# A change to a kernel

A Trainium2 kernel in raw Bass. Each change is traced through the code before it is run; then its result is given, and at the end why.

## The inputs

From the reference program:

~~~python
D_MODEL = 1024
BATCH = 1
SEQ = 512
DEPTH = 1
N_META = 16
GRID_W = 64
NA_WIN_ROWS = 8
NA_WIN_COLS = 16
NA_HEADS = 8
NA_HEAD_DIM = 64
NA_WIDTH = NA_HEADS * NA_HEAD_DIM
GLA_HEADS = 4
GLA_DK = 64
GLA_DV = 128
GLA_KW = GLA_HEADS * GLA_DK
GLA_VW = GLA_HEADS * GLA_DV
GLA_GATE_RANK = 16
GLA_GATE_TAU = 16.0
GLA_CHUNK = 64
MIX_WIDTH = NA_WIDTH + GLA_VW
IN_COLS = 3 * NA_WIDTH + 2 * GLA_KW + 2 * GLA_VW + 2 * GLA_GATE_RANK
D_FF = 2816
CONV_W = 3
RMS_EPS = 1e-6
N_HEADS = 8
HEAD_DIM = 64
ATTN_WIDTH = N_HEADS * HEAD_DIM
IDX_HEADS = 8
IDX_DIM = 64
TOPK_MAX = 256
Q_BLOCK = 128
CONV_CH = 512
CONV_WIDTH = 31
D_FF_2 = -(-8 * D_MODEL // (3 * 256)) * 256
N_MOD = 6
EPS = 1e-6
_drawn_inputs = setup_inputs
def setup_inputs(seed=0):
    out = dict(first_inputs(seed))
    for name, value in second_inputs(seed + 1).items():
        if name != "x":
            out[name + "_2"] = value
    return out
def setup_inputs(seed=0):
    import zlib
    import numpy as np
    out = dict(_drawn_inputs(seed))
    spreads = {}
    factors = {'ffn_conv_b': 3.201,
     'norm_mix_g_2': 8.0,
     'b_dw_2': 23.913,
     'conv_ln_g_2': 37.753,
     'conv_ln_b_2': 39.032,
     'norm_ffn_g_2': 8.0,
     'b_ada_2': 4.335,
     'norm_final_g_2': 7.697}
    for name, (base, spread) in spreads.items():
        noise = np.random.default_rng([zlib.crc32(name.encode()), seed]).standard_normal(out[name].shape)
        drawn = base * np.exp(spread * noise) if base else spread * noise
        out[name] = __import__('jax').numpy.asarray(drawn.astype(out[name].dtype))
    for name, factor in factors.items():
        out[name] = (out[name] * factor).astype(out[name].dtype)
    return out
~~~

## The kernel

This version passes the check below. Parts that the changes do not touch are left out, as marked.

~~~python
import numpy as np
import concourse.bass as bass
from concourse import mybir
from contextlib import ExitStack
F32 = mybir.dt.float32
F32R = mybir.dt.float32r
I32 = mybir.dt.int32
ALU = mybir.AluOpType
ACT = mybir.ActivationFunctionType
AX = mybir.AxisListType
P = 128
D = 1024
KD = D // P
SEQ = 512
META = 16
T = META + SEQ
EPS = 1e-6
GRID_W, GRID_R = 64, 8
NA_H, DH = 8, 64
GLA_H, DK, DV, CHUNK = 4, 64, 128, 64
NCHUNK = SEQ // CHUNK + 1
RANK = 16
ZW = 2 * RANK
DFF = 2816
JF = DFF // P
CONVF = 3
CONV_CH, CONV_W = 512, 31
NMOD = 6
UROW = 576
FT0 = 12
FT = T - FT0
TOPK = 128
TAKEN = -3e38
RING = 4
BLK = 8
ADA_RING = 5
ADA_EARLY = 40
VECS = [("mix_pre", 8), ("na_gain", 4), ("gate_bias", 4), ("gla_gain", 1), ("mix_post", 8),
        ("ffn_pre", 8), ("cw", 44 * CONVF), ("cb", 44), ("ffn_post", 8),
        ("mix2", 8), ("w_dw", 4 * CONV_W), ("b_dw", 4), ("ln_g", 4), ("ln_b", 4), ("ffn2", 8),
        ("b_ada", 48), ("final", 8), ("c", 8), ("eps", 1)]
VCOL = {}
_at = 0
for _n, _w in VECS:
    VCOL[_n] = _at
    _at += _w
NVEC = _at
UNITS = [("z", 1), ("q_gl", 2), ("k_gl", 2), ("v_gl", 4), ("mixed", 16), ("w_o", 8), ("ffn_in", 2 * JF), ("ffn_out", 24),
         ("u2", 8), ("qi2", 4), ("ki2", 1), ("q2", 4), ("k2", 4), ("v2", 4),
         ("ga2", 8), ("gb2", 8), ("proj2", 8), ("out2", 8), ("ffn_in2", 2 * JF), ("ffn_out2", 24)]
U0 = {}
_at = 0
for _n, _w in UNITS:
    U0[_n] = _at
    _at += _w
NUNIT = _at
T0 = {}
_at = 0
for _n, _w in UNITS:
    T0[_n] = _at
    _at += {"ffn_out": 8, "ffn_out2": 0, "proj2": 16, "out2": 0}.get(_n, _w)
# ... lines 62 to 68 stand in the diff
def na_places(a):
    c0, W = na_window(a)
    body, meta = (META, 0) if a < 2 else (0, 8 * W)
    bias = (0, 272, 288, 688)[a]
    return c0, W, body, meta, bias
def na_window(a):
    lo, hi = max(0, 16 * (a - 1)), min(GRID_W, 16 * (a + 2))
    return lo, hi - lo
def chunk_place(c):
    if c == 0:
        return 4, 0, META, 0
    return (c - 1) // 2, CHUNK * ((c - 1) % 2), CHUNK, META + CHUNK * (c - 1)
def conv_order():
    order = [(0, k) for k in range(14)]
    for j in range(3):
        first = [(j, k) for k in range(14, CONV_W)]
        second = [(j + 1, k) for k in range(14)]
        for i, op in enumerate(first):
            order.append(op)
            if i < len(second):
                order.append(second[i])
    return order + [(3, k) for k in range(14, CONV_W)]
def ada_by(j):
    return min(ADA_EARLY, ADA_RING + 5 * j // 3)
def gate_pieces(st):
    share = [4, 5] * 4 + [2, 2, 2, 2, 2, 2, 2, 2] + [3, 3, 2]
    first = 4 + sum(share[:st])
    return list(range(first, first + share[st]))
def build(nc, wstream, ada, hT, vecs, consts, masks, scanm, bias, up, out):
    ctx = ExitStack()
    with ctx:
        def sb(name, shape, at, dt=F32):
            return nc.alloc_sbuf_tensor_at(name, shape, dt, offset=at)
        class Signals(dict):
            def __missing__(self, name):
                self[name] = ctx.enter_context(nc.semaphore(name))
                return self[name]
        s = Signals()
        at = 16512
        h = sb("h", [P, KD, T], at); at += KD * T * 4
        U_AT = at
        uhi = sb("uhi", [P, KD, UROW], at, F32R)[:, :, 0:T]; at += KD * UROW * 4
        ulo = sb("ulo", [P, KD, UROW], at, F32R)[:, :, 0:T]; at += KD * UROW * 4
        xhi = sb("xhi", [P, KD, SEQ], U_AT + 512, F32R)
        xlo = sb("xlo", [P, KD, SEQ], U_AT + 512 + KD * SEQ * 4, F32R)
        raw = sb("raw", [P, RING, BLK * P], at)
        wlo = sb("wlo", [P, RING, BLK * P], at, F32R); at += RING * BLK * P * 4
        whi = sb("whi", [P, RING, BLK * P], at, F32R); at += RING * BLK * P * 4
        vec = sb("vec", [P, NVEC], at); at += -(-4 * NVEC // 64) * 64
        ident = sb("ident", [P, P], at); at += 512
        ones = sb("ones", [P, P], at); at += 512
        small = sb("small", [P, 160], at); at += 640
        A0 = -(-at // 64) * 64
        def arena(offset):
            return A0 + offset
        def v(name, k=0, n=1):
            return vec[:, VCOL[name] + k:VCOL[name] + k + n]
        csilu = small[:, 0:8]
        mod = small[:, 8:56]
        gm2 = small[:, 56:64]
        gf2 = small[:, 64:72]
# ... lines 130 to 347 left out
        def _(pe):
# ... lines 349 to 498 left out
            def piece(x):
                i, r = x // 4, x % 4
                n, t = U0["mixed"] + i, T0["mixed"] + i
                if r == 0:
                    unit_ready(n)
                    pe.wait_ge(s["evac_done"], t if i else t - 1)
                ins = product(G[:, 0], n % RING, [(k, k) for k in (2 * r, 2 * r + 1)], uhi, ulo, 0, T,
                              first=(r == 0), last=(r == 3), halves=None if MIXED[i][0] == "g" else ROWS4)
                if r == 3:
                    ins.then_inc(s["unit_used"], 1)
# ... lines 509 to 513 left out
            for x in range(4):
                piece(x)
# ... lines 516 to 518 left out
            for i in range(5):
# ... lines 520 to 522 left out
                if i < 4:
                    piece(4 + i)
            pe.wait_ge(s["kend_done"], 4)
            for i in range(5):
# ... lines 527 to 530 left out
                piece(8 + i)
            for i in range(NCHUNK - 1):
# ... lines 533 to 545 left out
                piece(13 + i)
# ... lines 547 to 579 left out
            piece(21)
            for i in range(5):
# ... lines 582 to 584 left out
                piece(22 + i)
            piece(27)
# ... lines 587 to 611 left out
                    pe.wait_ge(s["na_s"], st)
                else:
                    pe.wait_ge(s["gln_done"], 4)
                first = 8 * c0 + (META if a >= 2 else 0)
                for par in range(2):
                    last = pe.matmul(B4[:, par, 0:8 * W + META], qna[par * DH:(par + 1) * DH, hp, META + P * a:META + P * (a + 1)],
                                     kna[par * DH:(par + 1) * DH, hp, first:first + 8 * W + META], start=True, stop=True)
                last.then_inc(s["na_s_ps"], 1)
            def na_transposes(st):
                c0, W, body, meta, _bias = na_places(st % 4)
                nb = W // 16
                turned_free(st)
                pe.wait_ge(s["vna_done"], 1 + sum(st >= x for x in (5, 9, 13)))
                if st >= 12:
                    pe.wait_ge(s["meta_s_read"], 1)
                if st >= 13:
                    pe.wait_ge(s["meta_pt"], 1)
                for par in range(2):
                    pe.wait_ge(s["na_p"], 2 * st + par + 1)
                    for b in range(nb):
                        pe.transpose(B4[:, 2 + par, b * P:(b + 1) * P],
                                     sc[:, st % 3, par, body + b * P:body + (b + 1) * P], ident[:, :])
                    pe.transpose(B4[0:META, 2 + par, nb * P:(nb + 1) * P], sc[:, st % 3, par, meta:meta + META], ident[:, :])\
                        .then_inc(s["na_t_ps"], 1)
            def na_values(st):
                hp, a = st // 4, st % 4
                c0, W = na_window(a)
                nb = W // 16
                if a == 0 and hp >= 1:
                    pe.wait_ge(s["na_rb"], hp)
                if a == 0 and hp >= 2:
                    pe.wait_ge(s["na_div"], hp - 1)
                if st == 0:
                    pe.wait_ge(s["gln_done"], 3)
                pe.wait_ge(s["vna_done"], hp + 1)
                pe.wait_ge(s["na_pt0"], st + 1)
                pe.wait_ge(s["na_pt1"], st + 1)
                for b in range(nb + 1):
                    n, tile = (P, c0 // 16 + b) if b < nb else (META, 4)
                    for par in range(2):
                        hh = 2 * hp + par
                        last = pe.matmul(G[par * DH:(par + 1) * DH, 1, hp % 2, a * P:(a + 1) * P],
                                         vna[0:n, tile, hh * DH:(hh + 1) * DH], pt[0:n, st % 2, par, b * P:(b + 1) * P],
                                         start=(b == 0), stop=(b == nb))
                last.then_inc(s["na_o_ps"], 1)
            def na_factors(hp):
                pe.wait_ge(s["na_rinv"], hp + 1)
                if hp >= 1:
                    pe.wait_ge(s["na_div"], hp)
                for a in range(4):
                    last = pe.transpose(G[:, 1, (hp + 1) % 2, a * P:(a + 1) * P],
                                        rbn[:, 2 * a:2 * a + 2, :].rearrange("p a d -> p (a d)"), ident[:, :])
                last.then_inc(s["na_r_ps"], 1)
            def meta_turn():
                pe.wait_ge(s["na_o_scaled"], 1)
                for f in range(4):
                    last = pe.transpose(G[:, 0, 1, f * META:(f + 1) * META], metok[:, f * P:(f + 1) * P], ident[0:META, 0:META])
                last.then_inc(s["na_turned"], 1)
            pe.wait_ge(s["gln_done"], 2)
            values_by_token(0)
            for st in range(18):
# ... lines 673 to 687 stand in the diff
                if st in (5, 9, 13):
                    turned_free(st)
                    values_by_token((st - 1) // 4)
                if st == 12:
                    turned_free(st)
                    for par in range(2):
                        for hp in range(4):
                            last = pe.matmul(B4[0:META, 2 + par, hp * META:(hp + 1) * META],
                                             qna[par * DH:(par + 1) * DH, hp, 0:META],
                                             kna[par * DH:(par + 1) * DH, hp, 0:META], start=True, stop=True)
                    last.then_inc(s["meta_s_ps"], 1)
                if st == 13:
                    pe.wait_ge(s["meta_e"], 1)
                    for hh in range(NA_H):
                        last = pe.transpose(B4[0:META, 3, P + hh * META:P + (hh + 1) * META],
                                            msc[:, hh * META:(hh + 1) * META], ident[0:META, 0:META])
                    last.then_inc(s["meta_t_ps"], 1)
                if st == 14:
                    pe.wait_ge(s["meta_pt"], 1)
                    pe.wait_ge(s["evac_done"], T0["w_o"])
                    for hh in range(NA_H):
                        i = 4 * (hh % 2) + hh // 2
                        last = pe.matmul(G[0:META, 0, 0, hh * DH:(hh + 1) * DH], mpt[:, i * META:(i + 1) * META],
                                         vna[0:META, 4, hh * DH:(hh + 1) * DH], start=True, stop=True)
                    last.then_inc(s["meta_o_ps"], 1)
                if st == 16:
                    meta_turn()
            W2 = U0["w_o"]
            def mixed_blocks(x, blocks, first, last):
                for i, k in enumerate(blocks):
                    split_ready("mix", k - 4 if k >= 4 else k + 4)
                    ins = product(G[:, 1 - x], (W2 + x) % RING, [(k, k)], uhi, ulo, FT0, FT,
                                  first=(first and i == 0), last=(last and i == len(blocks) - 1))
                return ins
            unit_ready(W2 + 1)
            pe.wait_ge(s["meta_kept"], 1)
            mixed_blocks(1, (4, 5, 6, 7), True, False)
            pe.wait_ge(s["na_s"], 16)
            pe.wait_ge(s["na_acc"], 3)
            for x in range(2):
                pe.matmul(B4[:, x, 0:T // 2], ones[:, :], accn[:, x * (T // 2):(x + 1) * (T // 2)], start=True, stop=False)
            pe.wait_ge(s["na_sq"], 4)
            pe.matmul(B4[:, 0, META:T // 2], ones[:, :], sqn[:, 1, META:T // 2], start=False, stop=True)
            pe.matmul(B4[:, 1, 0:T // 2], ones[:, :], sqn[:, 1, T // 2:T], start=False, stop=True).then_inc(s["na_ss"], 1)
            unit_ready(W2)
            pe.wait_ge(s["na_div"], 4)
            mixed_blocks(0, (4, 5, 6, 7), True, False)
            for k in range(4):
                for x in range(2):
                    last = mixed_blocks(x, (k,), False, k == 3)
                    if k == 3:
                        last.then_inc(s["unit_used"], 1)
            for i in range(2, 7):
                fm_tile(U0["w_o"] + i, T0["w_o"] + i, FT0, FT, order=GLA_FIRST)
            n, t, hw = U0["w_o"] + 7, T0["w_o"] + 7, FT // 2
            unit_ready(n)
            tile_free(t)
            product(G[:, t % 2, 0:1], n % RING, [(k, k) for k in GLA_FIRST], uhi, ulo, FT0, hw).then_inc(s["tile_half"], 1)
            product(G[:, t % 2, 1:2], n % RING, [(k, k) for k in GLA_FIRST[:4]], uhi, ulo, FT0 + hw, hw, last=False)
            sum_half("mix_post", 0)
            product(G[:, t % 2, 1:2], n % RING, [(k, k) for k in GLA_FIRST[4:]], uhi, ulo, FT0 + hw, hw, first=False)\
# ... lines 749 to 890 left out
                    pe.wait_ge(s["ln_added"], 6)
                    pe.matmul(G[:, 0, 1, :], ones[:, :], lnt[:, 0, :], start=True, stop=True).then_inc(s["ln_ps"], 1)
            def gate_piece(x):
                quarter(*(("ga2", x // 4) if x < 32 else ("gb2", x // 4 - 8)), x % 4)
            def scores2(r):
                b, m = r // 4, r % 4
                if r >= 1:
                    pe.wait_ge(s["s2_read"], 2 * r)
                else:
                    pe.wait_ge(s["idx_acc"], 24)
                    pe.wait_ge(s["evac_done"], T0["k2"] + 4)
                for par in range(2):
                    last = pe.matmul(B4[:, par, 0:P * (b + 1)], q2[par * 64:(par + 1) * 64, m, P * b:P * (b + 1)],
                                     k2[par * 64:(par + 1) * 64, m, 0:P * (b + 1)], start=True, stop=True)
                last.then_inc(s["s2_ps"], 1)
            def transposes2(r):
                b = r // 4
                for par in range(2):
                    pe.wait_ge(s["p2_done"], 2 * r + par + 1)
                    if r >= 1:
                        pe.wait_ge(s["pt2_done"], 2 * r + par - 1)
                    for c in range(b + 1):
                        last = pe.transpose(G[:, par, 1, c * P:(c + 1) * P], S2[:, 2 * (r % 2) + par, c * P:(c + 1) * P], ident[:, :])
                    last.then_inc(s["t2_ps"], 1)
            def values2(r):
                b, m = r // 4, r % 4
                pe.wait_ge(s["pt2_done"], 2 * r + 2)
                if m == 0 and b >= 1:
                    pe.wait_ge(s["rb_done"], b)
                if m == 0 and b >= 2:
                    pe.wait_ge(s["al_done"], b - 1)
                for c in range(b + 1):
                    for par in range(2):
                        hh = 2 * m + par
                        last = pe.matmul(B4[par * 64:(par + 1) * 64, 2 + b % 2, m * P:(m + 1) * P],
                                         v2[:, c, hh * 64:(hh + 1) * 64], pt2[r % 2][:, par, c * P:(c + 1) * P],
                                         start=(c == 0), stop=(c == b))
                last.then_inc(s["o2_ps"], 1)
            def factors2(b):
                pe.wait_ge(s["rinv2"], b + 1)
                if b >= 1:
                    pe.wait_ge(s["al_done"], b)
                for m in range(4):
                    last = pe.transpose(B4[:, 2 + (b + 1) % 2, m * P:(m + 1) * P],
                                        rbc[:, 2 * m:2 * m + 2, :].rearrange("p a d -> p (a d)"), ident[:, :])
                last.then_inc(s["r2_ps"], 1)
            for x in range(3):
                gate_piece(x)
            scores2(0)
            pe.wait_ge(s["lnc_done"], 4)
            pe.wait_ge(s["lnv_read"], 1)
            pe.wait_ge(s["evac_done"], T0["v2"] + 4)
            for i in range(4):
                if i >= 2:
                    pe.wait_ge(s["v2_done"], i - 1)
                for f in range(4):
                    last = pe.transpose(G[:, i % 2, 1, f * P:(f + 1) * P], v2T[:, f, i * P:(i + 1) * P], ident[:, :])
                last.then_inc(s["v2_ps"], 1)
            gate_piece(3)
            pe.wait_ge(s["v2_done"], 4)
            for st in range(19):
# ... lines 952 to 968 stand in the diff
                unit_ready(n)
                if i == 0:
                    pe.wait_ge(s["cl_done"], 4)
                if i == 1:
                    pe.wait_ge(s["pt2_done"], 32)
                    pe.wait_ge(s["al_done"], 4)
                for ct in range(2):
                    x = 2 * i + ct
                    pe.wait_ge(s["evac_done"], T0["proj2"] + (x - 1 if i == 0 else x - 3))
                    last = product(proj_bank(x).unsqueeze(1), n % RING, [(4 * ct + k, k) for k in range(4)], hi, lo, 0, SEQ)
                    last.then_inc(s["proj_first" if ct == 0 else "unit_used"], 1)
            pe.wait_ge(s["evac_done"], T0["out2"] - 2)
            two_tiles(U0["out2"], T0["out2"], lambda k: pe.wait_ge(s["ml_done"], k + 1), mh, ml, W=SEQ,
                      free=lambda t: None)
            for i in range(2, 8):
                n, t = U0["out2"] + i, T0["out2"] + i
                unit_ready(n)
                residual_free("out2", i)
                if i < 7:
                    product(G[:, t % 2], n % RING, [(k, k) for k in range(KD)], mh, ml, 0, SEQ).then_inc(s["unit_used"], 1)
                else:
                    product(G[:, t % 2, 0:1], n % RING, [(k, k) for k in range(KD)], mh, ml, 0, HW).then_inc(s["tile_half"], 1)
                    product(G[:, t % 2, 1:2], n % RING, [(k, k) for k in range(4)], mh, ml, HW, HW, last=False)
                    sum_half("ffn2", 0)
                    product(G[:, t % 2, 1:2], n % RING, [(k, k) for k in range(4, KD)], mh, ml, HW, HW, first=False)\
                        .then_inc(s["unit_used"], 1)
            sum_half("ffn2", 1)
            ffn_in("ffn_in2", "ffn2", SEQ)
            mod_turned(5, ada_sum, G[:, :, 1, :])
            ffn_out("ffn_out2", lambda t: residual_free("ffn_out2", t - T0["ffn_out2"]))
        @block.scalar
        def _(act):
            rounded = [0]
            def hi_through(n):
                while rounded[0] <= min(n, NUNIT - 1):
                    m = rounded[0]
                    act.wait_ge(s[f"unit_in{m % RING}"], 16 * (m // RING) + 16)
                    act.activation(whi[:, m % RING, :], raw[:, m % RING, :], ACT.Copy).then_inc(s["unit_hi"], 1)
                    rounded[0] += 1
            def ln_and_exp():
                nc.scalar.preload_act_table_set("natural_log_exp_and_others")
            def square(norm, k, src):
                r, W = NORMS[norm]
                depth = square_depth(norm)
                if k >= depth:
                    if norm in ADDED:
                        act.wait_ge(s["sq_added"], added_before(norm) + k + 1 - depth)
                    else:
                        act.wait_ge(s["sq_used"], KD * unadded(norm) + k - 1)
                act.activation(scratch(norm)[0][:, k % depth, 0:W], src, ACT.Square).then_inc(s["sq_done"], 1)
            def root(norm):
                r, W = NORMS[norm]
                nh, hw = norm_halves(W)
                rstd = scratch(norm)[2]
                if norm in ADDED:
                    act.wait_ge(s["ss_ps"], ADDED.index(norm) + 1)
                else:
                    act.wait_ge(s["sq_used"], KD * (unadded(norm) + 1))
                act.activation(rstd[:, 0:W].rearrange("p (x w) -> p x w", x=nh), B4[:, 0:nh, 0:hw], ACT.Ln,
                               bias=v("eps"), scale=1.0 / D).then_inc(s["ln_done"], 1)
# ... lines 1029 to 1138 left out
            def after_piece(x):
                if x % 4 == 3:
                    i = x // 4
                    hi_through(U0["mixed"] + i + RING - 1)
                    if i == 4:
                        act.wait_ge(s["evac_done"], T0["mixed"] + 4)
                        act.activation(csilu, v("c", 0, 8), ACT.Silu).then_inc(s["csilu"], 1)
                        act.activation(sg[:, :, :], sg[:, :, :], ACT.Silu).then_inc(s["sg_done"], 1)
                        ln_and_exp()
            for x in range(4):
                after_piece(x)
            for i in range(5):
                n = P if i < 4 else META
                act.wait_ge(s["vgl_ps"], i + 1)
                act.activation(vgl[0:n, i, :], B4[0:n, i % 4, :], ACT.Copy).then_inc(s["vgl_done"], 1)
                if i < 4:
                    after_piece(4 + i)
            act.wait_ge(s["vgl_ps"], 5)
            for i in range(5):
                n = P if i < 4 else META
                act.wait_ge(s["kend_ps"], i + 1)
                act.activation(kendT[0:n, i, :], B4[0:n, (i + 1) % 4, :], ACT.Copy).then_inc(s["kendT_done"], 1)
                after_piece(8 + i)
            for x in range(13, 22):
                after_piece(x)
            for i in range(5):
                n, t0 = (P, META + P * i) if i < 4 else (META, 0)
                act.wait_ge(s["ogl_ps"], i + 1)
                for par in range(2):
                    ins = act.activation(oT[:, par:4:2, t0:t0 + n],
                                         G[:, 1, par, 0:2 * P].rearrange("p (a n) -> p a n", a=2)[:, :, 0:n], ACT.Copy)
                ins.then_inc(s["ogl_done"], 1)
                after_piece(22 + i)
            act.wait_ge(s["ogl_done"], 5)
            for hh in range(GLA_H):
                act.activation(gsq[:, hh, :], oT[:, hh, :], ACT.Square).then_inc(s["gsq_done"], 1)
            after_piece(27)
            for hh in range(GLA_H):
                act.wait_ge(s["gss_ps"], hh + 1)
                bank = G[:, 1, :, 0:T // 2] if hh == 2 else B4[:, 2 * (hh % 3 % 2):2 * (hh % 3 % 2) + 2, 0:T // 2]
                act.activation(grs[:, hh, :].rearrange("p (x w) -> p x w", x=2), bank, ACT.Ln,
                               bias=v("eps"), scale=1.0 / DV).then_inc(s["gln_done"], 1)
            def vna_evac(hp):
                act.wait_ge(s["vna_ps"], hp + 1)
                act.activation(vna[:, 0:4, hp * P:(hp + 1) * P], B4[:, 2, :].rearrange("p (a n) -> p a n", a=4), ACT.Copy)
                act.activation(vna[0:META, 4, hp * P:(hp + 1) * P], B4[0:META, 3, 0:P], ACT.Copy).then_inc(s["vna_done"], 1)
            def na_exp(st):
                hp, a = st // 4, st % 4
                W = na_window(a)[1]
                act.wait_ge(s["na_nmx"], st + 1)
                if a == 0 and hp >= 2:
                    act.wait_ge(s["na_rinv"], hp - 1)
                for par in range(2):
                    act.activation(sc[:, st % 3, par, 0:8 * W + META], sc[:, st % 3, par, 0:8 * W + META], ACT.Exp,
                                   bias=nmx[:, 2 * (st % 3) + par:2 * (st % 3) + par + 1],
                                   accum_out=row_sum[:, hp % 2, 2 * a + par:2 * a + par + 1]).then_inc(s["na_p"], 1)
            def na_pt_evac(st):
                nb = na_window(st % 4)[1] // 16
                act.wait_ge(s["na_t_ps"], 2 * st + 1)
                if st >= 2:
                    act.wait_ge(s["na_o_ps"], st - 1)
                act.activation(pt[:, st % 2, 0, 0:(nb + 1) * P], B4[:, 2, 0:(nb + 1) * P], ACT.Copy).then_inc(s["na_pt0"], 1)
            def na_factor_kept(hp):
                act.wait_ge(s["na_r_ps"], hp + 1)
                if hp >= 1:
                    act.wait_ge(s["na_div"], hp)
                act.activation(rbs[:, :], G[:, 1, (hp + 1) % 2, :], ACT.Copy).then_inc(s["na_rb"], 1)
            def na_square(hp):
                act.wait_ge(s["na_div"], hp + 1)
                if hp >= 2:
                    act.wait_ge(s["na_acc"], 1)
                act.activation(sqn[:, hp % 2, META:T], otT[:, hp, META:T], ACT.Square).then_inc(s["na_sq"], 1)
            vna_evac(0)
# ... lines 1212 to 1223 stand in the diff
                    act.activation(grs[:, :, :], grs[:, :, :], ACT.Exp, scale=-0.5).then_inc(s["grs_done"], 1)
                if st in (3, 7):
# ... lines 1226 to 1232 stand in the diff
                    act.activation(msc[:, :], msc[:, :], ACT.Exp).then_inc(s["meta_e"], 1)
                    act.wait_ge(s["meta_t_ps"], 1)
                if st in (5, 9, 13):
                    vna_evac((st - 1) // 4)
                if st == 13:
                    act.activation(mpt[:, :], B4[0:META, 3, P:2 * P], ACT.Copy).then_inc(s["meta_pt"], 1)
                if st in (14, 15):
                    act.wait_ge(s["unit_used"], U0["w_o"])
                    for k in (0, 1) if st == 14 else (2, 3):
                        act.wait_ge(s["ogl_out"], k + 1)
                        act.activation(uhi[:, 4 + k, :], oT[:, k, :], ACT.Copy).then_inc(s["uhi_done"], 1)
                if st in (6, 10, 14):
                    na_square((st - 6) // 4)
                if st == 16:
                    act.wait_ge(s["na_turned"], 1)
                    act.activation(otT[:, :, 0:META], G[:, 0, 1, 0:4 * META].rearrange("p (f n) -> p f n", f=4), ACT.Copy)\
                        .then_inc(s["meta_kept"], 1)
                    act.wait_ge(s["meta_kept"], 1)
                    act.activation(sqm[:, :, :], otT[:, :, 0:META], ACT.Square).then_inc(s["meta_sq"], 1)
                if st in (5, 9, 13, 17):
                    na_factor_kept((st - 5) // 4)
            na_square(3)
            act.wait_ge(s["na_ss"], 1)
            act.activation(rstdn[:, :].rearrange("p (x w) -> p x w", x=2), B4[:, 0:2, 0:T // 2], ACT.Ln,
                           bias=v("eps"), scale=1.0 / 512).then_inc(s["na_ln"], 1)
            act.wait_ge(s["na_ln"], 1)
            act.activation(rstdn[:, :], rstdn[:, :], ACT.Exp, scale=-0.5).then_inc(s["na_rstd"], 1)
            for f in range(4):
                act.wait_ge(s["na_u"], f + 1)
                act.activation(uhi[:, f, :], sqn[:, f % 2, :], ACT.Copy).then_inc(s["uhi_done"], 1)
            ln_and_exp()
            for i in range(7):
                t = T0["w_o"] + i
                evac("w_o", i, m1[:, i, :], W=FT, ahead=0)
                act.wait_ge(s["evac_done"], t + 1)
                square("mix_post", i, m1[:, i, :])
                hi_through(U0["w_o"] + i + RING - 1)
            t = T0["w_o"] + 7
            for half in range(2):
                cols = slice(FT // 2 * half, FT // 2 * (half + 1))
                if half == 0:
                    act.wait_ge(s["tile_half"], HALVED.index("mix_post") + 1)
                else:
                    act.wait_ge(s["unit_used"], U0["w_o"] + 8)
                square_half("mix_post", half, G[:, t % 2, half, 0:FT // 2])
                act.activation(m1[:, 7, cols], G[:, t % 2, half, 0:FT // 2], ACT.Copy)\
                    .then_inc(s["half_step" if half == 0 else "evac_done"], 1)
                hi_through(U0["w_o"] + 7 + RING - 1)
                root_half("mix_post", half)
            for k in range(KD):
                act.wait_ge(s["h_done"], k + 1)
                square("ffn_pre", k, h[:, k, FT0:T])
                act.activation(uhi[:, k, 0:FT], h[:, k, FT0:T], ACT.Copy, scale=v("ffn_pre", k)).then_inc(s["uhi_done"], 1)
            root("ffn_pre")
            def ffn_act(p):
                x = p % 3
                for n in (U0["ffn_in"] + 2 * p, U0["ffn_in"] + 2 * p + 1):
                    tile_ready(n)
                    hi_through(n + RING - 1)
                act.wait_ge(s["conv_done"], 2 * p + 2)
# ... lines 1293 to 1499 left out
        def _(dve):
# ... lines 1501 to 1643 left out
            def after_piece(x):
                if x % 4 < 3:
                    return
                i = x // 4
                kind, m = MIXED[i]
                dve.wait_ge(s["unit_used"], U0["mixed"] + i + 1)
                if kind == "g":
                    normed(sg[:, m, :], G[:, 0])
                elif kind == "v":
                    if m >= 2:
                        dve.wait_ge(s["vna_ps"], m - 1)
                    evac_columns(i, vT[:, m % 2, :])
                else:
                    evac_columns(i, (qna if kind == "q" else kna)[:, m, :])
            for x in range(13):
                after_piece(x)
            dve.memset(S[:, 0, 0, :, :], 0.0)
            link(dve.memset(S[:, 1, NCHUNK - 1, :, :], 0.0))
            for i in range(NCHUNK - 1):
# ... lines 1663 to 1671 left out
                after_piece(13 + i)
            dve.wait_ge(s["gmask_in"], 16)
            link(dve.memset(Amat[:, :, :], 0.0))
            for i in range(5):
# ... lines 1676 to 1681 left out
                        if d == 1:
                            link(last)
                        last = dve.copy_predicated(
                            Amat[0:n, i % 2, 256 * par:256 * par + 256].rearrange("p (a c) -> p a c", a=2)[:, :, 0:n],
                            gmask[0:n, d, 0:n].unsqueeze(1).broadcast_to([n, 2, n]),
                            B4[0:n, 2 * (i % 2) + par, 256 * d:256 * d + 256].rearrange("p (a c) -> p a c", a=2)[:, :, 0:n])
                last.then_inc(s["amat_done"], 1)
                after_piece(21 + i)
            after_piece(26)
            after_piece(27)
            def gla_output(hh):
                dve.wait_ge(s["grs_done"], 1)
                dve.wait_ge(s["sg_done"], 1)
                link(dve.scalar_tensor_tensor(oT[:, hh, :], oT[:, hh, :], v("gla_gain"), grs[:, hh, :],
                                              ALU.mult, ALU.mult))
                dve.tensor_tensor(oT[:, hh, :], oT[:, hh, :], sg[:, hh, :], ALU.mult).then_inc(s["ogl_out"], 1)
            def na_soft(st):
                hp, a = st // 4, st % 4
                c0, W, body, meta, first = na_places(a)
                b = st % 3
                N = 8 * W + META
                if a == 0:
                    dve.wait_ge(s[f"bias_in{hp % 2}"], 16 * (hp // 2) + 16)
                dve.wait_ge(s["na_s_ps"], st + 1)
                if st >= 3:
                    dve.wait_ge(s["na_t_ps"], 2 * (st - 2))
                dve.scalar_tensor_tensor(sc[:, b, :, 0:N], B4[:, 0:2, 0:N], DH ** -0.5, biasn[:, hp % 2, :, first:first + N],
                                         ALU.mult, ALU.add).then_inc(s["na_s"], 1)
                dve.wait_ge(s["na_s"], st + 1)
                dve.tensor_reduce(nmx[:, 2 * b:2 * b + 2], sc[:, b, :, 0:N], AX.X, ALU.max, negate=True)\
                   .then_inc(s["na_nmx"], 1)
            def na_pt_copy(st):
                nb = na_window(st % 4)[1] // 16
                dve.wait_ge(s["na_t_ps"], 2 * st + 2)
                if st >= 2:
                    dve.wait_ge(s["na_o_ps"], st - 1)
                dve.tensor_copy(pt[:, st % 2, 1, 0:(nb + 1) * P], B4[:, 3, 0:(nb + 1) * P]).then_inc(s["na_pt1"], 1)
            def na_inverse(hp):
                dve.wait_ge(s["na_p"], 8 * (hp + 1))
                link(dve.reciprocal(rinv, row_sum[:, hp % 2, :]))
                if hp >= 1:
                    dve.wait_ge(s["na_r_ps"], hp)
                dve.tensor_copy(rbn[:, :, :], rinv.unsqueeze(2).broadcast_to([P, 8, DH])).then_inc(s["na_rinv"], 1)
            def na_divide(hp):
                dve.wait_ge(s["na_rb"], hp + 1)
                dve.wait_ge(s["na_o_ps"], 4 * (hp + 1))
                dve.tensor_tensor(otT[:, hp, META:T].rearrange("p (r c) -> p c r", r=GRID_R),
                                  G[:, 1, hp % 2, :].rearrange("p (c r) -> p c r", r=GRID_R),
                                  rbs[:, :].rearrange("p (c r) -> p c r", r=GRID_R), ALU.mult).then_inc(s["na_div"], 1)
            def na_add(hp):
                dve.wait_ge(s["na_sq"], hp + 1)
                a = accn[:, META:T]
                if hp >= 2:
                    dve.wait_ge(s["na_acc"], 1)
                dve.tensor_tensor(a, sqn[:, 0, META:T] if hp == 1 else a, sqn[:, hp % 2, META:T], ALU.add).then_inc(s["na_acc"], 1)
            def gla_low(k):
                dve.wait_ge(s["uhi_done"], SPLITS["mix"] + k + 1)
                dve.tensor_tensor(ulo[:, 4 + k, :], oT[:, k, :], uhi[:, 4 + k, :].bitcast(F32), ALU.subtract)\
                   .then_inc(s["ulo_done"], 1)
            for st in range(18):
# ... lines 1742 to 1748 stand in the diff
                if st == 13:
                    dve.wait_ge(s["meta_s_ps"], 1)
                    ms = msc.rearrange("p (h k) -> p h k", h=NA_H)
                    dve.tensor_scalar(msc.rearrange("p (a n) -> p a n", a=2), B4[0:META, 2:4, 0:64],
                                      DH ** -0.5, None, ALU.mult).then_inc(s["meta_s_read"], 1)
                    dve.wait_ge(s["meta_s_read"], 1)
# ... lines 1755 to 1764 stand in the diff
                    na_inverse(st // 4 - 1)
                if st in (11, 15):
                    na_add(st // 4 - 1)
                if st == 15:
                    link(dve.tensor_reduce(mx[0:META].rearrange("p (b a) -> p a b", a=2),
                                           ms.rearrange("p (a b) k -> p a b k", a=2), AX.X, ALU.add))
                    link(dve.reciprocal(mx[0:META], mx[0:META]))
                    dve.wait_ge(s["meta_o_ps"], 1)
                    dve.tensor_tensor(metok[:, :].rearrange("p (h e) -> p h e", h=NA_H),
                                      G[0:META, 0, 0, :].rearrange("p (h e) -> p h e", h=NA_H),
                                      mx[0:META].unsqueeze(2).broadcast_to([META, NA_H, DH]), ALU.mult)\
                       .then_inc(s["na_o_scaled"], 1)
                    gla_low(0)
                    gla_low(1)
                if st == 16:
                    gla_low(2)
                    gla_low(3)
            dve.wait_ge(s["meta_sq"], 1)
            dve.tensor_reduce(accn[:, 0:META], sqm[:, :, :].rearrange("p f n -> p n f"), AX.X, ALU.add).then_inc(s["na_acc"], 1)
            na_divide(3)
            dve.wait_ge(s["na_rstd"], 1)
            for f in range(5):
                if f < 4:
                    if f >= 2:
                        dve.wait_ge(s["ulo_done"], SPLITS["mix"] + 4 + f - 1)
                    dve.scalar_tensor_tensor(sqn[:, f % 2, :], otT[:, f, :], v("na_gain", f), rstdn[:, :], ALU.mult, ALU.mult)\
                       .then_inc(s["na_u"], 1)
                if f >= 1:
                    q = f - 1
                    dve.wait_ge(s["uhi_done"], SPLITS["mix"] + 4 + q + 1)
                    dve.tensor_tensor(ulo[:, q, :], sqn[:, q % 2, :], uhi[:, q, :].bitcast(F32), ALU.subtract)\
                       .then_inc(s["ulo_done"], 1)
            for k in range(1, KD - 1):
                add_square("mix_post", k)
            dve.wait_ge(s["half_step"], HALF_SQUARED["mix_post"] + 2)
            dve.wait_ge(s["rstd_done"], 2)
            for k in range(KD + 2):
                if k < KD:
                    if k >= 2:
                        dve.wait_ge(s["h_done"], k - 1)
                    dve.scalar_tensor_tensor(ub2[:, k % 2, 0:FT], m1[:, k, 0:FT], v("mix_post", k), rstd2[:, 0:FT],
                                             ALU.mult, ALU.mult).then_inc(s["normed"], 1)
                if 1 <= k <= KD:
                    q = k - 1
                    dve.wait_ge(s["normed"], q + 1)
                    dve.tensor_tensor(h[:, q, FT0:T], h[:, q, FT0:T], ub2[:, q % 2, 0:FT], ALU.add).then_inc(s["h_done"], 1)
                if k >= 2:
                    q = k - 2
                    dve.wait_ge(s["uhi_done"], SPLITS["ffn_pre"] + q + 1)
                    dve.scalar_tensor_tensor(ulo[:, q, 0:FT], h[:, q, FT0:T], v("ffn_pre", q), uhi[:, q, 0:FT].bitcast(F32),
                                             ALU.mult, ALU.subtract).then_inc(s["ulo_done"], 1)
            dve.wait_ge(s["ulo_done"], SPLITS["ffn_pre"] + KD)
            dve.wait_ge(s["rstd_done"], 3)
            def take(p, half):
                n, t = U0["ffn_in"] + 2 * p + half, T0["ffn_in"] + 2 * p + half
                dve.wait_ge(s["unit_used"], n + 1)
                if p >= 3:
                    dve.wait_ge(s["conv_done"], 2 * p - 5 + half)
                dve.tensor_tensor((av, ag)[half][:, p % 3, 0:FT].rearrange("p (x w) -> p x w", x=2), G[:, t % 2, 0:2, 0:FT // 2],
                                  rstdf[:, :].rearrange("p (x w) -> p x w", x=2), ALU.mult).then_inc(s["evac_done"], 1)
# ... lines 1825 to 1993 left out
            def soft2(r):
# ... lines 1995 to 1997 left out
                x, ps = S2[:, 2 * (r % 2):2 * (r % 2) + 2, 0:W], B4[:, 0:2, 0:W]
# ... lines 1999 to 2001 left out
                link(dve.scalar_tensor_tensor(ps, mask, -1e30 if b else 1.0, ps, ALU.mult, ALU.add))
                if r >= 2:
                    dve.wait_ge(s["t2_ps"], 2 * r - 2)
                for par in range(2):
                    dve.scalar_tensor_tensor(x[:, par, :], dtab[:, 384 - P * b:384 - P * b + W], 2.0 ** -(2 * m + par + 1), ps[:, par, :],
# ... lines 2007 to 2212 left out
~~~

## The check

Each version is built for the chip and then run in the instruction-level simulator with its race detector on. The run must end, and the outputs must be finite and agree with the reference within bounds. A version can fail by a data race, a semaphore race, a deadlock, NaN or inf, wrong values, a read of memory that it has not written, or a refusal by the build. The simulator fills memory that was never written with NaN and refuses most reads of bytes that still belong to an earlier tile.

## Change 1, to the kernel above

~~~diff
--- before.py
+++ after.py
@@ -62,7 +62,7 @@
 MIXED = [("g", 0), ("g", 1), ("g", 2), ("g", 3), ("q", 0), ("k", 0), ("v", 0),
          ("q", 1), ("k", 1), ("v", 1), ("q", 2), ("k", 2), ("v", 2), ("q", 3), ("k", 3), ("v", 3)]
 GLA_PIECES = 28
-NA_SHARE = [3, 2, 3, 2, 3, 3, 2, 3, 2, 3, 3, 3, 2, 2, 0, 0, 0, 0]
+NA_SHARE = [4, 2, 2, 4, 2, 2, 4, 2, 2, 4, 2, 2, 2, 2, 0, 0, 0, 0]
 def na_pieces(st):
     first = GLA_PIECES + sum(NA_SHARE[:st])
     return list(range(first, first + NA_SHARE[st]))
@@ -673,15 +673,11 @@
                 ps = na_pieces(st)
                 if st < 16:
                     na_scores(st)
-                for x in ps[0:1]:
-                    piece(x)
                 if 1 <= st <= 16:
                     na_transposes(st - 1)
-                for x in ps[1:2]:
-                    piece(x)
                 if 2 <= st <= 17:
                     na_values(st - 2)
-                for x in ps[2:3]:
+                for x in ps:
                     piece(x)
                 if st in (5, 9, 13, 17):
                     na_factors((st - 5) // 4)
@@ -952,17 +948,15 @@
                 ps = gate_pieces(st)
                 if 1 <= st < 16:
                     scores2(st)
-                for x in ps[0:2]:
-                    gate_piece(x)
                 if 1 <= st <= 16:
                     transposes2(st - 1)
-                for x in ps[2:4]:
-                    gate_piece(x)
                 if 2 <= st <= 17:
                     values2(st - 2)
+                for x in ps[0:3]:
+                    gate_piece(x)
                 if st >= 5 and st % 4 == 1:
                     factors2(st // 4 - 1)
-                for x in ps[4:]:
+                for x in ps[3:]:
                     gate_piece(x)
             for i in range(8):
                 n, hi, lo = U0["proj2"] + i, (ch, ah)[i % 2], (cl, al)[i % 2]
@@ -1212,12 +1206,8 @@
             act.wait_ge(s["gln_done"], 4)
             for st in range(18):
                 ps = na_pieces(st)
-                for x in ps[0:1]:
-                    after_piece(x)
                 if 1 <= st <= 16:
                     na_pt_evac(st - 1)
-                for x in ps[1:2]:
-                    after_piece(x)
                 if st < 16:
                     na_exp(st)
                 if st == 0:
@@ -1226,7 +1216,7 @@
                     act.wait_ge(s["na_s"], st + 1)
                     hp = st // 4 + 2
                     act.dma_start(biasn[:, hp % 2, :, :], bias[:, hp, :, :]).then_inc(s[f"bias_in{hp % 2}"], 16)
-                for x in ps[2:3]:
+                for x in ps:
                     after_piece(x)
                 if st == 13:
                     act.wait_ge(s["meta_s"], 1)
@@ -1742,7 +1732,9 @@
                 ps = na_pieces(st)
                 if st < 16:
                     na_soft(st)
-                for x in ps[0:1]:
+                if 1 <= st <= 16 and st != 13:
+                    na_pt_copy(st - 1)
+                for x in ps:
                     after_piece(x)
                 if 1 <= st <= 4:
                     gla_output(st - 1)
@@ -1755,10 +1747,8 @@
                     link(dve.tensor_reduce(mx[0:META], ms, AX.X, ALU.max))
                     dve.tensor_tensor(ms, ms, mx[0:META].unsqueeze(2).broadcast_to([META, NA_H, META]), ALU.subtract)\
                        .then_inc(s["meta_s"], 1)
-                if 1 <= st <= 16:
+                if st == 13:
                     na_pt_copy(st - 1)
-                for x in ps[1:3]:
-                    after_piece(x)
                 if st in (6, 10, 14):
                     na_divide(st // 4 - 1)
                 if st in (4, 8, 12, 16):
~~~

### Trace

1. The hunks, in order.
 - `NA_SHARE` has new numbers; `na_pieces` spreads pieces 28 to 63 differently over `st`.
 - PE mixed loop: the pieces (`G[:, 0]`, `unit_used`, `evac_done`) all move behind `na_transposes(st - 1)` and `na_values(st - 2)`.
 - PE gate loop: `gate_piece` for `ps[0:3]` moves behind `transposes2` and `values2`, and `ps[3:]` goes behind `factors2`.
 - ACT loop: all `after_piece` calls follow `na_pt_evac` and `na_exp`.
 - DVE loop: `na_pt_copy(st - 1)` moves up to just after `na_soft`, except at st 13. All `after_piece` calls stand before `gla_output` and before the st 13 meta block.
 - DVE: `na_pt_copy` stays behind the meta block at st 13 only, and the late `after_piece` loop for `ps[1:3]` is gone.

2. Does the share still cover every piece? Old sum: 3+2+3+2+3+3+2+3+2+3+3+3+2+2 = 36. New sum: 4+2+2+4+2+2+4+2+2+4+2+2+2+2 = 36. Both run from 28 to 63, which is 9 units of 4. Every piece is called once on each engine, since each loop is now `for x in ps`.

3. The new placement is st0 28-31 (q1), st1 32-33, st2 34-35 (k1), st3 36-39 (v1), st4 40-41, st5 42-43 (q2), st6 44-47 (k2), st7 48-49, st8 50-51 (v2), st9 52-55 (q3), st10 56-57, st11 58-59 (k3), st12 60-61, st13 62-63 (v3).
 Are the operands ready for the scores? Head pair 1 scores at st4, and k1 ends at st2. Pair 2 scores at st8, and k2 ends at st6. Pair 3 scores at st12, and k3 ends at st11. `values_by_token` runs at st 5, 9 and 13, and v1, v2, v3 end at st 3, 8 and 13. At st13 PE issues the pieces before `values_by_token(3)`. The placement is in time.

4. Can DVE's `vT[:, m % 2, :]` overwrite a value still being read? For m=2 the line `dve.wait_ge(s["vna_ps"], m - 1)` wants 1, from `values_by_token(0)` before the loop. For m=3 it wants 2, from PE st5. Neither is late, and the guards are unchanged.

5. First trips. PE st0: scores(0), pieces 28-31. DVE st0: `na_soft(0)`, then `after_piece(31)`, which waits for unit 7 of mixed. PE reaches piece 31 with nothing from a later DVE stage. ACT st0: `na_exp(0)` waits for `na_nmx` 1 from `na_soft(0)`, then `after_piece(31)` only rounds weights.
 PE st1: scores(1), then transposes(0) needing `na_p` 1 and 2 from ACT st0, then pieces 32 and 33. Piece 32 waits for the evacuation of unit 7, done by DVE st0. DVE st1: `na_pt_copy(0)` needs `na_t_ps` 2, issued by PE ahead of the pieces. No cycle here.

6. A middle trip, st6. PE: scores(6), transposes(5), values(4), pieces 44-47. values(4) has a=0, hp=1 and waits for `na_rb` 1. ACT gives that at st5 after `na_factors(0)` of PE st5, which wants `na_rinv` 1 from `na_inverse(0)` at DVE st4. transposes(5) wants `vna_done` 2, from ACT st5. DVE st6: `na_pt_copy(5)` wants `na_o_ps` 4, that is values(3) at PE st5. Then `after_piece(47)` wants a unit that PE issues in st6 after waits already satisfied. The trip closes.

7. Trip st12. PE: scores(12), transposes(11), values(10), pieces 60 and 61, then the meta scores into `B4[0:META, 2 + par, ...]` with `.then_inc(s["meta_s_ps"], 1)`. DVE st12 copies the turned tile 11 before any piece, and pieces 60 and 61 return at `x % 4 < 3`. `turned_free` is left out, but the order of DVE copy 11 and this matmul is not shifted unfavourably. Nothing stalls.

8. Trip st13. DVE did the meta block before `after_piece(63)` in the old order: old ps was 62, 63, with `ps[0:1]` = 62 returning at once and 63 called after the meta block. In the new order DVE runs `na_soft(13)`, then `after_piece(62)` and `after_piece(63)`, then `if st == 13:` with `dve.wait_ge(s["meta_s_ps"], 1)` and the `tensor_scalar` ending `.then_inc(s["meta_s_read"], 1)`.
 For x=63: 63 % 4 = 3, i = 15, so `dve.wait_ge(s["unit_used"], U0["mixed"] + i + 1)` wants `U0["mixed"] + 16`. Unit 15's increment comes from `if r == 3: ins.then_inc(s["unit_used"], 1)` in `piece(63)` on PE.

9. Can PE reach `piece(63)` first? PE st13 runs `na_scores(13)`, then `na_transposes(12)`, then `na_values(11)`, then pieces 62 and 63. Inside `na_transposes(12)` stands `if st >= 12: pe.wait_ge(s["meta_s_read"], 1)`. The argument is 12, so the wait is live. The printed increment of `meta_s_read` is the DVE instruction in the st13 meta block, queued after the wait for unit 15.
 So PE waits for `meta_s_read` before issuing piece 63, and DVE waits for piece 63 before incrementing `meta_s_read`. Each wait precedes the other's signal in its own queue.

10. Could another increment break the ring? `unit_used` counts units consumed on PE. The later unit increments stand further down the same PE program, behind the same wait. Reaching `U0["mixed"] + 16` needs the sixteenth mixed unit. ACT cannot help: at st13 `na_pt_evac(12)` wants `na_t_ps` 25, whose transpose is behind PE's blocked wait. The meta scores themselves were issued at PE st12, so `meta_s_ps` is available but DVE never gets to it. In the old order PE put `piece(62)` before the transposes and `piece(63)` after, and DVE's meta block preceded 63, so the ring was absent. The author kept `na_pt_copy(12)` behind the meta block for this same signal, but moved `after_piece(63)` ahead of it.

11. The gate hunk, briefly. Shares are 4,5 four times, then eight 2s, then 3,3,2, for 19 stages. `ps[0:3]` and `ps[3:]` still partition each list in order. The consumers' lines for these pieces are left out, so their order cannot be checked; they lie later than st13 of the mixed loop in PE's program.

12. Weighing. Shares, slots and the trips through st12 hold. At st13 the cycle between `meta_s_read` and `unit_used` does not depend on timing and comes before anything in the gate loop. The forecast is that PE and DVE stop on each other and the run does not end.

Verdict before the run: it deadlocks (chance of passing: 3 in 100).

### Result

The version deadlocked.

~~~text
DeadlockException: Deadlock detected!
simulate(): machine quiescent with 17 timeline(s) still parked — deadlock:
  core 0 I-10787: parked on SemWait { wait: SyncWait { sync_type: semaphore, id: 160, ant_name: Some("na_t_ps"), wait_mode: sem_ge_imm, wait_value: Some(25), wait_reg: None }, receive_overhead_ns: 4 }
  core 0 I-12616: parked on SemWait { wait: SyncWait { sync_type: semaphore, id: 117, ant_name: Some("unit_used"), wait_mode: sem_ge_imm, wait_value: Some(25), wait_reg: None }, receive_overhead_ns: 11 }
  core 0 I-252: parked on SemWait { wait: SyncWait { sync_type: semaphore, id: 117, ant_name: Some("unit_used"), wait_mode: sem_ge_imm, wait_value: Some(25), wait_reg: None }, receive_overhead_ns: 0 }
  core 0 I-3098: parked on SemWait { wait: SyncWait { sync_type: semaphore, id: 169, ant_name: Some("meta_s_read"), wait_mode: sem_ge_imm, wait_value: Some(1), wait_reg: None }, receive_overhead_ns: 12 }
  core 0 I-805: parked on SemWait { wait: SyncWait { sync_type: semaphore, id: 131, ant_name: Some("unit_hi"), wait_mode: sem_ge_imm, wait_value: Some(28), wait_reg: None }, receive_overhead_ns: 35 }
[cut]
~~~

## Trying a fix

Steps 8 and 9 found it: U0["mixed"] is 9, so after_piece(63) is parked on unit_used 25, while na_transposes(12) is parked on meta_s_read 1; ACT's na_t_ps 25 follows. Only at st 13 must DVE's pieces return behind the meta block. The message is cut.

~~~diff
--- before.py
+++ after.py
@@ -1735,6 +1735,7 @@
                 if 1 <= st <= 16 and st != 13:
                     na_pt_copy(st - 1)
-                for x in ps:
-                    after_piece(x)
+                if st != 13:
+                    for x in ps:
+                        after_piece(x)
                 if 1 <= st <= 4:
                     gla_output(st - 1)
@@ -1750,4 +1751,6 @@
                 if st == 13:
                     na_pt_copy(st - 1)
+                    for x in ps:
+                        after_piece(x)
                 if st in (6, 10, 14):
                     na_divide(st // 4 - 1)
~~~

DVE now signals meta_s_read before it asks for unit 15 of mixed, so PE can pass na_transposes(12) and issue piece(63). The copy of turned tile 12 precedes the piece wait, as at other stages, and v3 is still evacuated in st 13. All counts and the piece order stay. The remaining risk is the gate loop, whose consumers are left out; PE's waits ahead of its pieces look satisfiable from the previous stage, so passing is likely. Chance of passing: 88 in 100.

The patched version passed the check.

The run confirms that with DVE's pieces 62 and 63 behind the meta block the kernel ends with outputs that pass; the patched version was not run on a chip. The patch cures the fault and drops no wait. It gives up only the early place of `after_piece` at st 13; the new shares and every other move stay. The view of the gate loop in the try rested on left-out consumers and was a guess; the passing run shows no fault there. PE's order could be mended instead: `piece(62)` and `piece(63)` have `r` 2 and 3 and wait for nothing in the printed code, so issuing them before `na_transposes(12)` would also break the ring (not run).

## Why change 1 failed

The deciding rule comes from the code and the message: each engine meets its waits in its own program order, so a signal queued behind a wait cannot help to satisfy that wait. Before the change, Vector's meta block stood ahead of its call for the last mixed piece, and that order protected these lines. The Trainium skill's page on debugging hangs lists unsatisfiable semaphore waits as a cause of hangs, so a chip would hang too (not run).

The trace in hindsight. The forecast was right, by the real cause. Steps 8 and 9 decided it, and they hold. Step 7 rested on the left-out `turned_free`, and its "not shifted unfavourably" was a guess. Step 10's remark on why the copy stayed behind the meta block guesses at intent. Step 11 left the gate consumers open. The patched version keeps those regroupings unchanged and passes, so in the simulator they cause no fault.

To carry over. When work is regrouped inside a software-pipelined loop on several engines, redo the one-off stages by hand: for each wait moved ahead of a signal in one queue, check that the awaited instruction does not itself stand behind a wait for that signal, directly or through other engines, as piece 63 stood behind `meta_s_read`.
